# A change to a kernel

A Trainium2 kernel in Tile. Each change is traced through the code before it is run; then its result is given, and at the end why.

## The inputs

From the reference program:

~~~python
D_MODEL = 2048
BATCH = 1
SEQ = 256
DEPTH = 1
DEC_BATCH = 1
DEC_SEQ = 64
PAST_LEN = 128
CHUNK = 64
Q_BLOCK = 128
EPS = 1e-6
NEG = -1e30
N_BRANCH = 4
BRANCH_W = D_MODEL // 4
HEAD_D = 64
H_A = BRANCH_W // HEAD_D
H_B = BRANCH_W // HEAD_D
N_PREV_CHUNKS = 8
B_REACH = N_PREV_CHUNKS * CHUNK
REL_CLIP = 256
H_C = BRANCH_W // (2 * HEAD_D)
T5_BUCKETS = 32
T5_MAX_DIST = 512
H_D = BRANCH_W // HEAD_D
MLA_NOPE = 64
MLA_ROPE = 32
MLA_V = 64
Q_LORA = 3 * D_MODEL // 16
KV_LORA = D_MODEL // 16
ROPE_THETA = 10000.0
MLA_SCALE = (MLA_NOPE + MLA_ROPE) ** -0.5
IN_WIDTHS = (3 * BRANCH_W, 3 * BRANCH_W, 3 * BRANCH_W, Q_LORA + KV_LORA + MLA_ROPE,
             N_BRANCH * BRANCH_W, N_BRANCH * D_MODEL)
D_IN = sum(IN_WIDTHS)
SPLIT_POINTS = tuple(int(c) for c in np.cumsum(IN_WIDTHS)[:-1])
kernel_name = 'hybrid_streaming_encoder_step'
_first_inputs = setup_inputs
_narrow_inputs = setup_inputs
~~~

The reference program's inputs, by name, type and shape:

~~~text
x_prompt: float32 [1, 256, 2048]
x_sample: float32 [1, 64, 2048]
cache_sb_k: float32 [1, 1, 128, 8, 64]
cache_sb_v: float32 [1, 1, 128, 8, 64]
cache_band_k: float32 [1, 1, 128, 8, 64]
cache_band_v: float32 [1, 1, 128, 8, 64]
cache_diff_k: float32 [1, 1, 128, 4, 2, 64]
cache_diff_v: float32 [1, 1, 128, 4, 128]
cache_mla_ckv: float32 [1, 1, 128, 128]
cache_mla_krope: float32 [1, 1, 128, 32]
norm_pre: float32 [1, 2048]
norm_post: float32 [1, 2048]
w_in: float32 [1, 2048, 15392]
band_bias: float32 [1, 513, 8]
t5_table: float32 [32, 4]
diff_lambda: float32 [1, 4, 64]
diff_subln: float32 [1, 128]
mla_q_norm: float32 [1, 384]
mla_w_q_up: float32 [1, 384, 768]
mla_kv_norm: float32 [1, 128]
mla_w_kv_up: float32 [1, 128, 1024]
w_branch: float32 [1, 4, 512, 2048]
w_out: float32 [1, 2048, 2048]
~~~

## The kernel

This version passes the check below. Parts that the changes do not touch are left out, as marked.

~~~python
import math
from contextlib import ExitStack
import numpy as np
import concourse.bass as bass
import concourse.tile as tile
from concourse import mybir
from concourse._compat import with_exitstack
F32 = mybir.dt.float32
F32R = mybir.dt.float32r
AF = mybir.ActivationFunctionType
OP = mybir.AluOpType
AX = mybir.AxisListType
D = 2048
KC = D // 128
SP = 256
SS = 64
T = SP + SS
PAST = 128
EPS = 1e-6
NEG = -1e30
DIN = 15392
COL_A, COL_B, COL_C, COL_D, COL_G, COL_M = 0, 1536, 3072, 4608, 5152, 7200
MLA_SCALE = 96.0 ** -0.5
LAM_INIT = 0.8 - 0.6 * math.exp(-0.0)
NCP = 128
C_TRI, C_MD, C_MS, C_CS, C_OH = 0, 128, 256, 384, 704
NCE = 1088
def make_consts():
    cp = np.zeros((128, NCP), np.float32)
    cp[:, 0:128] = np.eye(128)
    ce = np.zeros((128, NCE), np.float32)
    i = np.arange(128)
    ce[:, C_TRI:C_TRI + 128] = i[:, None] > i[None, :]
    ce[:, C_MD:C_MD + 128] = i[:, None] < i[None, :]
    m = (i[:64, None] < i[None, :64]).astype(np.float32)
    ce[:64, C_MS:C_MS + 64] = m
    ce[:64, C_MS + 64:C_MS + 128] = m
    inv = np.float32(10000.0) ** (-np.arange(0, 32, 2, dtype=np.float32) / np.float32(32))
    pos = np.concatenate([np.arange(SP), PAST + np.arange(SS)]).astype(np.float32)
    ang = pos[None, :] * inv[:, None]
    cos, sin = np.cos(ang), np.sin(ang)
    for b in (0, 64):
        ce[b:b + 64, C_CS:C_CS + T] = np.concatenate([cos, cos, -sin, sin])
    rel = np.arange(384) - 255
    n = np.abs(rel)
    nf = np.maximum(n, 1).astype(np.float32)
    large = 8 + (np.log(nf / np.float32(8)) / np.float32(math.log(64.0)) * np.float32(8)).astype(np.int32)
    bucket = np.where(rel > 0, 16, 0) + np.where(n < 8, n, np.minimum(large, 15))
    ce[bucket, C_OH + np.arange(384)] = 1.0
    return cp, ce
@with_exitstack
def hybrid_streaming_kernel(ctx, tc, ins, outs):
    nc = tc.nc
    ctx.enter_context(tc.manual_schedule())
    PSUM = bass.MemoryType.PSUM
    def flat(ap, spec):
        return ap.rearrange(spec)
    x_p = flat(ins["x_prompt"], "b s d -> (b s) d")
    x_s = flat(ins["x_sample"], "b s d -> (b s) d")
# ... lines 60 to 67 left out
    def rows(ap):
        names = "l b s" + "".join(" d%d" % i for i in range(len(ap.shape) - 3))
        tail = " ".join("d%d" % i for i in range(len(ap.shape) - 3))
        return ap.rearrange(f"{names} -> (l b s) ({tail})")
    O = {k: v if len(v.shape) == 2 else rows(v) for k, v in outs.items() if k not in ("xp", "xs")}
    CKT = {"A": ins["sb_k_t"], "B": ins["band_k_t"], "C": ins["diff_k_t"]}
    CV = {"A": rows(ins["cache_sb_v"]), "B": rows(ins["cache_band_v"]), "C": rows(ins["cache_diff_v"])}
    OUTK = {"A": "o_sb_k_t", "B": "o_band_k_t", "C": "o_diff_k_t"}
    OUTV = {"A": ("sb_v_p", "sb_v_s"), "B": ("band_v_p", "band_v_s"), "C": ("diff_v_p", "diff_v_s")}
    cpool = ctx.enter_context(tc.tile_pool(name="cpool", bufs=1))
    wpool = ctx.enter_context(tc.tile_pool(name="wpool", bufs=1))
    xpool = ctx.enter_context(tc.tile_pool(name="xpool", bufs=1))
    sgpool = ctx.enter_context(tc.tile_pool(name="sgpool", bufs=1))
    dpool = ctx.enter_context(tc.tile_pool(name="dpool", bufs=1, space=bass.MemoryType.DRAM))
    psm = ctx.enter_context(tc.tile_pool(name="psm", bufs=2, space=PSUM))
    psa = ctx.enter_context(tc.tile_pool(name="psa", bufs=4, space=PSUM))
    def att():
        return psa.tile([128, 512], F32, name="att", tag="att", bufs=4)
    ppool_ctx = ExitStack()
    ppool = ppool_ctx.enter_context(tc.tile_pool(name="ppool", bufs=1))
    xt = ppool.tile([128, 3, D], F32, name="xt")
    xf = ppool.tile([128, KC, T], F32, name="xf")
    ident = cpool.tile([128, NCP], F32, name="ident")
    nrm = cpool.tile([128, 40], F32, name="nrm")
    nc.scalar.dma_start(nrm, ins["nrm"])
    npre, npost = nrm[:, 0:16], nrm[:, 16:32]
    def load_x(a, b):
        nc.sync.dma_start(xf[:, a:b, :], ins["x_t"][a * 128:b * 128, :].rearrange("(k p) t -> p k t", p=128))
    eps = cpool.tile([128, 1], F32, name="eps")
    nc.gpsimd.memset(eps, EPS)
    warm = cpool.tile([128, 1], F32, name="warm")
    nc.scalar.activation(warm, eps, AF.Copy)
    ones = cpool.tile([128, 128], F32, name="ones")
    nc.gpsimd.memset(ones, 1.0)
    xhi = xpool.tile([128, KC, T], F32R, name="xhi", tag="xhi")
    xlo = xpool.tile([128, KC, T], F32R, name="xlo", tag="xlo")
    gate = xpool.tile([128, 4, 4, T], F32, name="gate", tag="gate")
    rstat = cpool.tile([128, 8], F32, name="rstat")
    rbc = cpool.tile([128, 2, T], F32, name="rbc")
    def rb(n, i=0, rows=slice(0, 128), cols=slice(0, T)):
        w = cols.stop - cols.start
        r = rbc[rows, i:i + 1, cols]
        return r if n == 1 else r.to_broadcast([rows.stop - rows.start, n, w])
    def scaled(out, ps, n, i=0, rows=slice(0, 128), cols=slice(0, T)):
        nc.vector.tensor_tensor(out, ps, rb(n, i, rows, cols), op=OP.mult)
    NRAW, NHL = 4, 4
    units = []
    def std_unit(src, kn, cols, mm, post=None):
        units.append(dict(src=src, kn=kn, cols=cols, mm=mm, post=post))
    def emit_load(u, parts=((0, 1),)):
        kn, c = u["kn"], u["cols"]
        if "raw" not in u:
            u["raw"] = wpool.tile([128, 1024], F32, name="raw", tag="raw", bufs=NRAW)
        raw = u["raw"][:, :kn * c].rearrange("p (k c) -> p k c", k=kn)
        src = u["src"].rearrange("(k p) c -> p k c", p=128)
        for a, b in parts:
            k0, k1 = (0, kn) if (a, b) == (0, 1) else (a, b)
            nc.sync.dma_start(raw[:, k0:k1, :], src[:, k0:k1, :])
    def split_part(u, k0, k1):
        a, b = k0 * u["cols"], k1 * u["cols"]
        if "hi" not in u:
            u["hi"] = wpool.tile([128, 1024], F32R, name="whi", tag="whi", bufs=NHL)
            u["lo"] = wpool.tile([128, 1024], F32R, name="wlo", tag="wlo", bufs=NHL)
        h, l, raw = u["hi"][:, a:b], u["lo"][:, a:b], u["raw"][:, a:b]
        nc.scalar.activation(h, raw, AF.Copy)
        nc.vector.tensor_tensor(l, raw, h.bitcast(F32), op=OP.subtract)
    def emit_split(u):
        n = u["kn"] * u["cols"]
        hi = wpool.tile([128, 1024], F32R, name="whi", tag="whi", bufs=NHL)
        raw = u["raw"][:, :n]
        if u.get("pack"):
            hl = hi.rearrange("p (k o c) -> p k o c", o=2, c=u["cols"])
            raw = raw.rearrange("p (k c) -> p k c", c=u["cols"])
            nc.scalar.activation(hl[:, :, 0, :], raw, AF.Copy)
            nc.vector.tensor_tensor(hl[:, :, 1, :], raw, hl[:, :, 0, :].bitcast(F32), op=OP.subtract)
            u["hi"] = hi
            return
        lo = wpool.tile([128, 1024], F32R, name="wlo", tag="wlo", bufs=NHL)
        h, l = hi[:, :n], lo[:, :n]
        if u.get("perm"):
            raw = raw.rearrange("p (h t c) -> p t h c", t=2, c=64)
            h = h.rearrange("p (t h c) -> p t h c", t=2, c=64)
            l = l.rearrange("p (t h c) -> p t h c", t=2, c=64)
        nc.scalar.activation(h, raw, AF.Copy)
        nc.vector.tensor_tensor(l, raw, h.bitcast(F32), op=OP.subtract)
        u["hi"], u["lo"] = hi, lo
    def mm3(out, wh, wl, xh, xl, first, last):
        nc.tensor.matmul(out, wh, xh, start=first, stop=False)
        nc.tensor.matmul(out, wh, xl, start=False, stop=False)
        nc.tensor.matmul(out, wl, xh, start=False, stop=last)
    def group(wsrc, r0, c0, KN, xh, xl, post, x0=0, pers=4, cols=256):
        box = {}
        assert pers * cols == 1024
        def mk(j):
            def mm(u):
                if j == 0:
                    box["ps"] = psm.tile([128, 2, 512], F32, name="pm", tag="pm", bufs=2)
                ps = box["ps"]
                h = u["hi"].rearrange("p (k c) -> p k c", c=cols)
                l = u["lo"].rearrange("p (k c) -> p k c", c=cols)
                for kk in range(pers):
                    k = j * pers + kk
                    for m in range(cols // 128):
                        mm3(ps[:, m, :T], h[:, kk, m * 128:(m + 1) * 128], l[:, kk, m * 128:(m + 1) * 128],
                            xh()[:, x0 + k, :], xl()[:, x0 + k, :], k == 0, k == KN - 1)
            return mm
        for j in range(KN // pers):
            last = j == KN // pers - 1
            std_unit(wsrc[r0 + j * pers * 128:r0 + (j + 1) * pers * 128, c0:c0 + cols], pers, cols, mk(j),
                     (lambda: post(box["ps"])) if last else None)
    XH, XL = (lambda: xhi), (lambda: xlo)
    def win(c0, post):
        group(w_in, 0, c0, KC, XH, XL, post)
    later = []
    MAXH, STEPS = 2, 1
    slot = [0]
    def step(gens, active=None, steps=None):
        n = 0
        for g in list(gens if active is None else gens[:active]):
            if g[1] > slot[0] or (steps and n == steps):
                continue
            n += 1
            try:
                w = next(g[0])
                g[1] = slot[0] + (w or 1)
            except StopIteration:
                gens.remove(g)
    class Queue(list):
        def append(self, g):
            super().append([g, 0])
    light, heavy = Queue(), Queue()
    def defer(fn, n=2):
        later.append([slot[0] + n, fn])
    def run_background():
        for e in list(later):
            if e[0] <= slot[0]:
                later.remove(e)
                e[1]()
        step(light)
        step(heavy, 1 if slot[0] <= M["last_q"] else MAXH, STEPS)
    R = {}
    p1_ctx = ExitStack()
    def open_phase1():
        p1 = p1_ctx.enter_context(tc.tile_pool(name="p1", bufs=1))
        R["p1"] = p1
        ce = p1.tile([128, C_OH], F32, name="ce")
        nc.scalar.dma_start(ce, ins["ce"][:, 0:C_OH])
        oh = p1.tile([128, 384], F32, name="oh", tag="bp", bufs=2)
# ... lines 216 to 219 left out
        mdz = p1.tile([128, 256], F32, name="mdz")
# ... lines 221 to 223 left out
        sm = p1.tile([128, 64], F32, name="smallp")
# ... lines 225 to 227 left out
        lv = p1.tile([128, 256], F32, name="lv", tag="lv")
        nc.scalar.dma_start(lv, bass.AP(tensor=dl.tensor, offset=dl.offset, ap=[[0, 128], [1, 256]]))
        R["lv"] = lv
        tab = p1.tile([128, 4], F32, name="tab")
# ... lines 232 to 234 left out
        scr = dpool.tile([128, 12, 384], F32, name="scr")
# ... lines 236 to 239 left out
    def setup_small():
        yield 6
        sm, p1 = R["sm"], R["p1"]
        lv = R["lv"].rearrange("p (a b d) -> p a b d", a=2, b=2)
        pr = p1.tile([128, 2, 64], F32, name="lvp", tag="lvp")
        nc.vector.tensor_tensor(pr, lv[:, :, 0, :], lv[:, :, 1, :], op=OP.mult)
        nc.vector.tensor_reduce(sm[:, 8:10], pr, axis=AX.X, op=OP.add)
        nc.scalar.activation(sm[:, 10:12], sm[:, 8:10], AF.Exp)
        nc.vector.tensor_tensor(sm[:, 12:13], sm[:, 11:12], sm[:, 10:11], op=OP.subtract)
        nc.vector.tensor_scalar(sm[:, 13:14], sm[:, 12:13], -LAM_INIT, None, op0=OP.add)
        nc.vector.memset(sm[:, 14:15], 1.0)
        nc.vector.tensor_copy(sm[64:128, 14:15], sm[64:128, 13:14])
        nc.vector.tensor_scalar(sm[:, 15:16], sm[:, 4:5], 1.0 - LAM_INIT, None, op0=OP.mult)
        yield
        ps = att()
        nc.tensor.matmul(ps[0:4, :384], R["tab"], R["oh"], start=True, stop=True)
        t5 = p1.tile([4, 384], F32, name="t5", tag="t0", bufs=2)
        nc.vector.tensor_copy(t5, ps[0:4, :384])
        t5d = dpool.tile([4, 384], F32, name="t5d")
# ... lines 259 to 262 left out
    def toeplitz(dst, h, c0, n, r=128):
        s = R["scr"][0, h]
        nc.gpsimd.dma_start(dst, bass.AP(tensor=s.tensor, offset=s.offset + 127 + c0,
                                         ap=[[12 * 384 - 1, r], [1, n]]))
    def load_bias(heads):
        p1 = R["p1"]
        bp = p1.tile([128, 2, 256], F32, name="bp", tag="bp", bufs=2)
        bs = p1.tile([128, 192], F32, name="bs", tag="bs", bufs=2)
        for j, h in enumerate(heads):
            toeplitz(bp[:, j, :], h, 0, 256)
        for j in range(2):
            h = heads[j % len(heads)]
            toeplitz(bs[64 * j:64 * j + 64, 0:64], h, 128, 64, 64)
            toeplitz(bs[64 * j:64 * j + 64, 64:192], h, 0, 128, 64)
        for j in range(len(heads)):
            nc.gpsimd.memset(bp[0:64, j, 192:256], NEG)
        return bp, bs
    def copy_on(i, out, in_):
        if i % 2 == 0:
            nc.vector.tensor_copy(out, in_)
        else:
            nc.scalar.activation(out, in_, AF.Copy)
    def qblk(q, p):
        return q[:, p, 256:384]
    def softmax_front(S, SSp, bias, bsamp, scale, z, mx, st):
        for j in range(2):
            b = bias[j]
            nc.vector.tensor_tensor_reduce(z[:, j * 384:j * 384 + 128], S[j][:, 0:128], b[:, 128:256], scale, -3e38,
                                           OP.add, OP.max, mx[:, 2 * j:2 * j + 1])
            nc.vector.tensor_tensor_reduce(z[:, j * 384 + 128:j * 384 + 384], S[j][:, 128:384], b, scale, -3e38,
                                           OP.add, OP.max, mx[:, 2 * j + 1:2 * j + 2])
        nc.vector.tensor_tensor_reduce(z[:, 768:960], SSp[:, 0:192], bsamp, scale, -3e38,
                                       OP.add, OP.max, mx[:, 4:5])
        nc.vector.tensor_scalar(mx[:, 5:10], mx[:, 0:5], -1.0, None, op0=OP.mult)
        for c, (a, b) in enumerate(BLK):
            nc.scalar.activation(z[:, a:b], z[:, a:b], AF.Exp, bias=mx[:, 5 + c:6 + c], accum_out=st[:, c:c + 1])
    BLK = ((0, 128), (128, 384), (384, 512), (512, 768), (768, 960))
    def pv64(z1, v, vc, n, p, first_use):
# ... lines 301 to 305 left out
                nc.tensor.matmul(o[64 * j:64 * j + 64, dst[0]:dst[1]], v[:, blk, vc + 64 * j:vc + 64 * j + 64],
                                 z1[:, j * 384 + src:j * 384 + src + w], start=blk == 0, stop=blk == 1)
        for j in range(2):
            nc.tensor.matmul(o[64 * j:64 * j + 64, 256:320], v[:, 2, vc + 64 * j:vc + 64 * j + 64],
                             z1[:, 768 + 64 * j:832 + 64 * j], start=True, stop=False)
        for j in range(2):
            nc.tensor.matmul(o[64 * j:64 * j + 64, 256:320], v[:, 3, vc + 64 * j:vc + 64 * j + 64],
                             z1[:, 896 + 64 * j:960 + 64 * j], start=False, stop=True)
        put(n, p, o[:, :T])
    done = {}
    def put(n, m, o):
        if done.get(("g", n, m)):
            nc.vector.tensor_tensor(gate[:, n, m, :], o, gate[:, n, m, :], op=OP.mult)
        else:
            nc.scalar.activation(gate[:, n, m, :], o, AF.Copy)
        done[("o", n, m)] = True
    def gate_post(n, m0):
        def post(ps):
            s = R["p1"].tile([128, 2, T], F32, name="sg1", tag="rt", bufs=1)
            scaled(s, ps[:, :, :T], 2)
            fresh = not done.get(("o", n, m0)) and not done.get(("o", n, m0 + 1))
            if fresh:
                nc.scalar.activation(gate[:, n, m0:m0 + 2, :], s, AF.Silu)
            else:
                nc.scalar.activation(s, s, AF.Silu)
            for i in range(2):
                m = m0 + i
                if done.get(("o", n, m)):
                    nc.vector.tensor_tensor(gate[:, n, m, :], gate[:, n, m, :], s[:, i, :], op=OP.mult)
                elif not fresh:
                    nc.vector.tensor_copy(gate[:, n, m, :], s[:, i, :])
                done[("g", n, m)] = True
        return post
    def transposes_pt(z):
        p1 = R["p1"]
        zt = p1.tile([128, 1024], F32, name="zt", tag="t1", bufs=2)
        for j in range(2):
            tp = att()
            for b in range(3):
                nc.tensor.transpose(tp[:, b * 128:(b + 1) * 128], z[:, j * 384 + b * 128:j * 384 + (b + 1) * 128], ident)
            copy_on(j, zt[:, j * 384:(j + 1) * 384], tp[:, :384])
        tp = att()
        nc.tensor.transpose(tp[:, 0:128], z[:, 832:960], ident)
        nc.tensor.transpose(tp[:, 128:256], z[:, 768:896], ident)
        copy_on(1, zt[:, 768:1024], tp[:, 0:256])
        return zt
    def attn_softmax(kind, n, hf, p, q, k, v, bias_heads=None):
        p1 = R["p1"]
        if kind == "D":
            yield 2
        if bias_heads is not None:
            bp, bsamp = load_bias(bias_heads)
            bias = [bp[:, 0], bp[:, 1 if len(bias_heads) > 1 else 0]]
        else:
            bias = [R["mdz"]] * 2
            bsamp = R["mdz"][:, 0:192]
        z = p1.tile([128, 1024], F32, name="z", tag="t0", bufs=2)
        mx = p1.tile([128, 16], F32, name="mx", tag="mx", bufs=4)
        st = p1.tile([128, 16], F32, name="st", tag="st", bufs=4)
        S = [att(), att()]
        SSp = att()
        if kind == "D":
# ... lines 368 to 371 left out
            for j in range(2):
                nc.tensor.matmul(SSp[64 * j:64 * j + 64, 0:192], q[:, 2 * p + j, 256:320], k[:, j, 256:448],
                                 start=True, stop=True)
            scale = MLA_SCALE
        else:
            for j in range(2):
                nc.tensor.matmul(S[j][:, 0:128], q[:, p, j * 384:j * 384 + 128], k[:, p, 0:128], start=True, stop=True)
                nc.tensor.matmul(S[j][:, 128:384], q[:, p, j * 384 + 128:j * 384 + 256], k[:, p, 0:256],
                                 start=True, stop=True)
            nc.tensor.matmul(SSp[:, 0:192], qblk(q, p), k[:, p, 256:448], start=True, stop=True)
            scale = 1.0
        softmax_front(S, SSp, bias, bsamp, scale, z, mx, st)
        yield 2
        rs = st[:, 8:13]
        nc.vector.reciprocal(rs, st[:, 0:5])
        if kind != "C":
            for c, (a, b) in enumerate(BLK):
                nc.vector.tensor_scalar(z[:, a:b], z[:, a:b], rs[:, c:c + 1], None, op0=OP.mult)
            yield 2
            zt = transposes_pt(z)
            yield 2
            pv64(zt, v, p * 128, n, 2 * hf + p, False)
            return
        sm = R["sm"]
        nc.vector.tensor_scalar(st[:, 13:15], rs[:, 2:4], sm[:, 13:14], None, op0=OP.mult)
        nc.vector.tensor_tensor(st[:, 15:16], rs[:, 4:5], sm[:, 14:15], op=OP.mult)
        for c in range(2):
            a, b = BLK[c]
            nc.vector.tensor_scalar(z[:, a:b], z[:, a:b], rs[:, c:c + 1], None, op0=OP.mult)
            nc.vector.scalar_tensor_tensor(z[:, a:b], z[:, 384 + a:384 + b], st[:, 13 + c:14 + c], z[:, a:b],
                                           op0=OP.mult, op1=OP.add)
        nc.vector.tensor_scalar(z[:, 768:960], z[:, 768:960], st[:, 15:16], None, op0=OP.mult)
        yield 2
        zt = p1.tile([128, 1024], F32, name="zt", tag="t1", bufs=2)
        tp = att()
# ... lines 407 to 412 left out
        copy_on(1, zt[:, 768:1024], tp[:, 0:256])
        yield 2
        o = att()
        vh = v[:, :, p * 128:(p + 1) * 128]
# ... lines 417 to 420 left out
        oc = p1.tile([128, 2, T], F32, name="oc", tag="t2", bufs=2)
        nc.scalar.activation(oc[:, 0, :], o[:, :T], AF.Copy)
        nc.vector.tensor_tensor(oc[:, 0, 256:320], oc[:, 0, 256:320], o[:, 320:384], op=OP.add)
        nc.scalar.activation(oc[:, 1, :], oc[:, 0, :], AF.Square)
        yield 2
        rs = rnorm_front([oc[:, 1, :]], 128)
        yield 2
        r = rnorm_back(rs)
        nc.vector.scalar_tensor_tensor(oc[:, 0, :], oc[:, 0, :], sm[:, 15:16], r, op0=OP.mult, op1=OP.mult)
        put(n, 2 * hf + p, oc[:, 0, :])
    def rnorm_front(sq, n):
        ps = att()
        rs = R["p1"].tile([128, 8], F32, name="rs", tag="rs", bufs=4)
        for t, a in enumerate((0, 128, 192)):
            for k, s in enumerate(sq):
                nc.tensor.matmul(ps[:, 2 * t:2 * t + 2], s[:, a:a + 128], ones[:, 0:2], start=k == 0, stop=k == len(sq) - 1)
        nc.scalar.activation(rs[:, 0:6], ps[:, 0:6], AF.Sqrt, bias=eps, scale=1.0 / n)
        nc.vector.reciprocal(rs[:, 0:6], rs[:, 0:6])
        return rs
    def rnorm_back(rs):
        ps = att()
        for t, a in enumerate((0, 128, 192)):
            nc.tensor.transpose(ps[:, a:a + 128], rs[:, 2 * t:2 * t + 1].to_broadcast([128, 128]), ident)
        return ps[:, :T]
    def attn_stick(n, hf, p, q, k, v):
        p1 = R["p1"]
        t0 = p1.tile([128, 1024], F32, name="a0", tag="t0", bufs=2)
        t1 = p1.tile([128, 1024], F32, name="a1", tag="t1", bufs=2)
        t2 = p1.tile([128, 1024], F32, name="a2", tag="t2", bufs=2)
        S = [att(), att(), att()]
        for j in range(2):
            nc.tensor.matmul(S[j][:, 0:256], k[:, p, 0:128], q[:, p, j * 384:j * 384 + 256], start=True, stop=True)
            nc.tensor.matmul(S[j][:, 256:384], k[:, p, 128:256], q[:, p, j * 384 + 128:j * 384 + 256],
                             start=True, stop=True)
        nc.tensor.matmul(S[2][:, 0:128], k[:, p, 320:448], qblk(q, p), start=True, stop=True)
        nc.tensor.matmul(S[2][:, 128:256], k[:, p, 256:384], qblk(q, p), start=True, stop=True)
        rg = ((0, 384), (384, 768), (768, 1024))
        for s, (a, b) in zip(S, rg):
            nc.scalar.activation(t0[:, a:b], s[:, :b - a], AF.Abs)
            nc.vector.tensor_scalar(t1[:, a:b], s[:, :b - a], 0.0, None, op0=OP.min)
            nc.scalar.activation(t2[:, a:b], s[:, :b - a], AF.Relu)
        nc.scalar.activation(t0, t0, AF.Exp, scale=-1.0)
        nc.scalar.activation(t0, t0, AF.Ln, bias=1.0)
        yield 2
        nc.vector.tensor_tensor(t2, t2, t0, op=OP.add)
        nc.vector.tensor_tensor(t1, t1, t0, op=OP.subtract)
        def mask(t):
            d = t[:, 0:768].rearrange("p (j b c) -> p j b c", j=2, b=3)[:, :, 0:3:2, :]
            md = R["ce"][:, C_MD:C_MD + 128].rearrange("p (j b c) -> p j b c", j=1, b=1).to_broadcast([128, 2, 2, 128])
            nc.vector.tensor_tensor(d, d, md, op=OP.mult)
            nc.vector.tensor_tensor(t[:, 896:1024], t[:, 896:1024], R["ce"][:, C_MS:C_MS + 128], op=OP.mult)
        mask(t2)
        yield 2
        L = [att(), att(), att()]
        tri = R["tri"]
        for j in range(2):
            a = j * 384
            nc.tensor.matmul(L[j][:, 0:256], tri, t2[:, a:a + 256], start=True, stop=False)
            nc.tensor.matmul(L[j][:, 128:256], ones, t2[:, a + 256:a + 384], start=False, stop=True)
            nc.tensor.matmul(L[j][:, 256:384], tri, t2[:, a + 256:a + 384], start=True, stop=True)
        nc.tensor.matmul(L[2][:, 0:128], tri, t2[:, 768:896], start=True, stop=False)
        nc.tensor.matmul(L[2][:, 0:128], ones, t2[:, 896:1024], start=False, stop=True)
        nc.tensor.matmul(L[2][:, 128:256], tri, t2[:, 896:1024], start=True, stop=True)
        for s, (a, b) in zip(L, rg):
            nc.vector.tensor_tensor(t1[:, a:b], t1[:, a:b], s[:, :b - a], op=OP.subtract)
        nc.scalar.activation(t1, t1, AF.Exp)
        yield 2
        mask(t1)
        yield 2
        pv64(t1, v, p * 128, n, 2 * hf + p, False)
    def half_branch(kind, n, hf, col):
        H = {}
        def post_q(ps):
            p1 = R["p1"]
            q = p1.tile([128, 2, 640], F32, name="q", tag="q", bufs=3)
            nc.gpsimd.memset(q[64:128, :, 0:320], 0.0)
            nc.gpsimd.memset(q[0:64, :, 320:640], 0.0)
            h0, h1 = slice(0, 64), slice(64, 128)
            scaled(q[0:64, :, 0:320], ps[0:64, :, :T], 2, 1, h0)
            scaled(q[64:128, :, 384:640], ps[64:128, :, 0:256], 2, 1, h1, slice(0, 256))
            scaled(q[64:128, :, 320:384], ps[64:128, :, 256:320], 2, 1, h1, slice(256, 320))
            H["q"] = q
        def post_k(ps):
            p1 = R["p1"]
            k = p1.tile([128, 2, 448], F32, name="k", tag="k", bufs=5)
            H["k"] = k
            scaled(k[:, :, 0:320], ps[:, :, :T], 2)
            f = slice(hf * 256, hf * 256 + 256)
            nc.gpsimd.dma_start(k[:, :, 320:448], CKT[kind][f, :].rearrange("(a p) t -> p a t", p=128))
            defer(lambda: nc.sync.dma_start(O[OUTK[kind]][f, :].rearrange("(a p) t -> p a t", p=128), k[:, :, 0:320]))
        def post_v(ps):
            p1 = R["p1"]
            vt = p1.tile([128, 2, T], F32, name="vt", tag="vt", bufs=1)
            nc.scalar.activation(vt, ps[:, :, :T], AF.Copy)
            v = p1.tile([128, 4, 256], F32, name="v", tag="v", bufs=3)
            H["v"] = v
            nc.gpsimd.memset(v[64:128, 3, :], 0.0)
            nc.gpsimd.dma_start(v[:, 2, :], CV[kind][:, hf * 256:hf * 256 + 256])
            light.append(v_prep(vt))
        def v_prep(vt):
            v = H["v"]
            yield 2
            tp = att()
            for b in range(2):
                for p in range(2):
                    nc.tensor.transpose(tp[:, b * 256 + p * 128:b * 256 + p * 128 + 128], vt[:, p, b * 128:(b + 1) * 128],
                                        ident)
            ts = att()
            for p in range(2):
                nc.tensor.transpose(ts[0:64, p * 128:(p + 1) * 128], vt[:, p, 256:320], ident)
            for b in range(2):
                nc.scalar.activation(v[:, b, :], tp[:, b * 256:(b + 1) * 256], AF.Copy, scale=rstat[:, 3 + b:4 + b])
            nc.scalar.activation(v[0:64, 3, :], ts[0:64, 0:256], AF.Copy, scale=rstat[0:64, 5:6])
            c0 = hf * 256
            def store():
                nc.sync.dma_start(O[OUTV[kind][0]][:, c0:c0 + 256].rearrange("(t p) c -> p t c", p=128), v[:, 0:2, :])
                r0 = 64 if kind == "B" else 0
                nc.sync.dma_start(O[OUTV[kind][1]][r0:r0 + 64, c0:c0 + 256], v[0:64, 3, :])
            defer(store)
            for p in range(2):
                if kind == "A":
                    heavy.append(attn_stick(n, hf, p, H["q"], H["k"], v))
                elif kind == "B":
                    heavy.append(attn_softmax("B", n, hf, p, H["q"], H["k"], v, [4 * hf + 2 * p, 4 * hf + 2 * p + 1]))
                else:
                    heavy.append(attn_softmax("C", n, hf, p, H["q"], H["k"], v, [8 + 2 * hf + p]))
        return [lambda: win(col + hf * 256, post_q), lambda: win(col + 512 + hf * 256, post_k),
                lambda: win(col + 1024 + hf * 256, post_v)]
    M = {}
    def post_d1(ps):
        p1 = R["p1"]
        M["qd"] = p1.tile([128, 3, T], F32, name="qd", tag="t0", bufs=2)
        M["kvd"] = p1.tile([128, 3, T], F32, name="kvd", tag="t1", bufs=2)
        scaled(M["kvd"][:, 0:1, :], ps[:, 1:2, :T], 1)
        scaled(M["qd"][:, 2:3, :], ps[:, 0:1, :T], 1)
        nc.scalar.activation(M["kvd"][:, 1, :], M["kvd"][:, 0, :], AF.Square)
        M["pc"] = p1.tile([128, 128], F32, name="pc", tag="pc")
        nc.gpsimd.dma_start(M["pc"], ins["ckv_t"])
        M["kr"] = sgpool.tile([96, 448], F32, name="kr", tag="sg", bufs=4)
        nc.gpsimd.dma_start(M["kr"][64:96, T:448], ins["krope_t"])
        light.append(kv_norm())
    def kv_norm():
        p1 = R["p1"]
# ... lines 564 to 569 left out
        M["ch"] = sgpool.tile([128, 448], F32R, name="ch", tag="sg", bufs=4)
        M["cl"] = sgpool.tile([128, 448], F32R, name="cl", tag="sg", bufs=4)
# ... lines 572 to 576 left out
    def post_d0(ps):
        p1 = R["p1"]
        qd = M["qd"]
        scaled(qd[:, 0:2, :], ps[:, :, :T], 2)
        sq = p1.tile([128, 3, T], F32, name="sq", tag="t2", bufs=2)
        nc.scalar.activation(sq, qd, AF.Square)
        M["sq"] = sq
        light.append(q_norm())
    def q_norm():
        p1 = R["p1"]
# ... lines 587 to 591 left out
        M["qh"] = p1.tile([128, 3, T], F32R, name="qh", tag="t1", bufs=2)
        M["ql"] = p1.tile([128, 3, T], F32R, name="ql", tag="t2", bufs=2)
# ... lines 594 to 598 left out
    def krope_units():
        box = {}
        def mk(j):
            def mm(u):
                if j == 0:
                    box["ps"] = psm.tile([128, 2, 512], F32, name="pm", tag="pm", bufs=2)
                h = u["hi"].rearrange("p (k c) -> p k c", c=128)
                ps = box["ps"][:, 0, :T]
                for kk in range(8):
                    k = 8 * j + kk
                    nc.tensor.matmul(ps, h[:, kk, :], xhi[:, k, :], start=k == 0, stop=False)
                    nc.tensor.matmul(ps, h[:, kk, :], xlo[:, k, :], start=False, stop=k == 15)
            return mm
        def post():
            p1, ps, ce, kr = R["p1"], box["ps"], R["ce"], M["kr"]
            ka = p1.tile([96, 2, T], F32, name="ka", tag="rt", bufs=1)
            nc.scalar.activation(ka[0:64, 0, :], ps[64:128, 0, :T], AF.Copy)
            nc.vector.tensor_tensor(ka[0:64, 0, :], ka[0:64, 0, :], ps[0:64, 0, :T], op=OP.add)
            nc.vector.tensor_tensor(ka[0:64, 0, :], ka[0:64, 0, :], rbc[0:64, 0, :], op=OP.mult)
            nc.vector.tensor_tensor(kr[64:96, 0:T], ka[0:32, 0, :], ce[0:32, C_CS:C_CS + T], op=OP.mult)
            nc.vector.tensor_tensor(ka[64:96, 1, :], ka[32:64, 0, :], ce[32:64, C_CS:C_CS + T], op=OP.mult)
            nc.vector.tensor_tensor(kr[64:96, 0:T], kr[64:96, 0:T], ka[64:96, 1, :], op=OP.add)
            defer(lambda: nc.sync.dma_start(O["o_krope_t"], kr[64:96, 0:T]))
# ... lines 622 to 624 left out
    def kv_unit(hf):
        def mm(u):
# ... lines 627 to 629 left out
            ps = psm.tile([128, 2, 512], F32, name="pm", tag="pm", bufs=2)
# ... lines 631 to 633 left out
            v = p1.tile([128, 4, 256], F32, name="v", tag="v", bufs=3)
# ... lines 635 to 637 left out
            TT = ((0, 128, 0), (128, 128, 1), (320, 128, 2), (256, 64, 3))
# ... lines 639 to 642 left out
            for i in range(2):
                k = p1.tile([96, 2, 448], F32, name="kd", tag="k", bufs=5)
# ... lines 645 to 649 left out
            for i in range(2):
                nc.vector.tensor_copy(M["k", 2 * hf + i][64:96],
                                      M["kr"][64:96].rearrange("p (o c) -> p o c", o=1).to_broadcast([32, 2, 448]))
        units.append(dict(src=w_kvup[:, hf * 512:(hf + 1) * 512], kn=1, cols=512, mm=mm, post=None, perm=True))
    def q_unit(p):
        box = {}
        def mm(u):
            h = u["hi"][:, :768].rearrange("p (k c) -> p k c", c=256)
            l = u["lo"][:, :768].rearrange("p (k c) -> p k c", c=256)
            ps = psm.tile([128, 2, 512], F32, name="pm", tag="pm", bufs=2)
            box["ps"] = ps
            for j in range(2):
                for k in range(3):
                    mm3(ps[:, j, :T], h[:, k, j * 128:(j + 1) * 128], l[:, k, j * 128:(j + 1) * 128],
                        M["qh"][:, k, :], M["ql"][:, k, :], k == 0, k == 2)
        def post():
            p1, ps, ce = R["p1"], box["ps"], R["ce"]
            if p % 2 == 0:
                M["q"] = p1.tile([96, 4, T], F32, name="qm", tag="q", bufs=3)
            q = M["q"]
            i = 2 * (p % 2)
            c = ce[64:96, C_CS:C_CS + T].rearrange("p (o c) -> p o c", o=1).to_broadcast([32, 2, T])
            s = ce[96:128, C_CS:C_CS + T].rearrange("p (o c) -> p o c", o=1).to_broadcast([32, 2, T])
            t = p1.tile([96, 2, T], F32, name="rt", tag="rt", bufs=1)
            nc.scalar.activation(q[0:64, i:i + 2, :], ps[0:64, :, :T], AF.Copy)
            nc.vector.tensor_tensor(q[64:96, i:i + 2, :], ps[64:96, :, :T], c, op=OP.mult)
            nc.vector.tensor_tensor(t[64:96], ps[96:128, :, :T], s, op=OP.mult)
            nc.vector.tensor_tensor(q[64:96, i:i + 2, :], q[64:96, i:i + 2, :], t[64:96], op=OP.add)
            heavy.append(attn_softmax("D", 3, p // 2, p % 2, q, M["k", p], M["v", p // 2]))
        units.append(dict(src=w_qup[:, p * 256:(p + 1) * 256], kn=3, cols=256, mm=mm, post=post))
    win(COL_D + 256, post_d1)
    win(COL_D, post_d0)
    krope_units()
    def gates(n, m):
        win(COL_G + n * 512 + m * 256, gate_post(n, 2 * m))
# ... lines 685 to 695 left out
    q_unit(3)
    M["last_q"] = len(units)
    for f in half_branch("A", 0, 1, COL_A) + half_branch("B", 1, 0, COL_B):
        f()
# ... lines 700 to 705 left out
    gates(1, 0)
    for f in half_branch("C", 2, 1, COL_C):
        f()
    gates(1, 1)
    for m in range(2):
        gates(2, m)
    n_phase1 = len(units)
    P2 = {}
    p2_ctx = ExitStack()
    SG = {}
    def merge_post(n):
        def post(ps):
            s = sgpool.tile([128, 2, T], F32, name="sg", tag="sg", bufs=4)
            scaled(s, ps[:, :, :T], 2)
            nc.scalar.activation(s, s, AF.Sigmoid)
            SG[n] = s
        return post
    def open_phase2():
        while light or heavy or later:
            slot[0] += 1
            run_background()
        p1_ctx.close()
        pool = p2_ctx.enter_context(tc.tile_pool(name="p2", bufs=1))
        P2["ghi"] = pool.tile([128, 16, T], F32R, name="ghi")
        P2["glo"] = pool.tile([128, 16, T], F32R, name="glo")
        P2["yhi"] = pool.tile([128, 16, T], F32R, name="yhi")
        P2["ylo"] = pool.tile([128, 16, T], F32R, name="ylo")
        P2["pool"] = pool
    def split_gated(n):
        def fn():
            g = gate[:, n]
            h, l = P2["ghi"][:, 4 * n:4 * n + 4, :], P2["glo"][:, 4 * n:4 * n + 4, :]
            for m in range(4):
                nc.scalar.activation(h[:, m], g[:, m], AF.Copy)
                nc.vector.tensor_tensor(l[:, m], g[:, m], h[:, m].bitcast(F32), op=OP.subtract)
        return fn
    def branch_post(i, n, dp):
        def post(ps):
            if "scr" not in P2:
                P2["scr"] = xpool.tile([128, 4936], F32, name="scr2", tag="gate")
                P2["n"] = 0
            scr = P2["scr"]
            def part(c):
                return scr[:, 2048 + c * 640:2688 + c * 640].rearrange("p (a t) -> p a t", a=2)
            if i == 0:
                P2["acc"] = part(dp % 2)
                nc.vector.tensor_tensor(P2["acc"], ps[:, :, :T], SG[n], op=OP.mult)
                return
            acc = P2["acc"]
            P2["n"] += 1
            t = part(2 + P2["n"] % 2)
            nc.vector.tensor_tensor(t, ps[:, :, :T], SG[n], op=OP.mult)
            nc.vector.tensor_tensor(acc, acc, t, op=OP.add)
            if i == 3:
                yh, yl = P2["yhi"][:, 2 * dp:2 * dp + 2, :], P2["ylo"][:, 2 * dp:2 * dp + 2, :]
                nc.scalar.activation(yh, acc, AF.Copy)
                nc.vector.tensor_tensor(yl, acc, yh.bitcast(F32), op=OP.subtract)
        return post
    GH, GL = (lambda: P2["ghi"]), (lambda: P2["glo"])
    order = (3, 0, 1, 2)
    pre = {}
    for dp in range(8):
        def branch(i, n):
            group(w_br, n * 512, dp * 256, 4, GH, GL, branch_post(i, n, dp), x0=4 * n)
        if dp == 0:
            for n in order:
                win(COL_M + n * D, merge_post(n))
            base = len(units) - 4
            for i in range(4):
                pre[base + i] = ([open_phase2] if i == 0 else []) + [split_gated(order[i])]
            for i, n in enumerate(order):
                branch(i, n)
        else:
            for i, n in enumerate(order):
                win(COL_M + n * D + dp * 256, merge_post(n))
                branch(i, n)
    E = {}
    def open_phase3():
        ytp = xpool.tile([128, 2, D], F32, name="ytp", tag="xhi")
        xrp = xpool.tile([128, 2, D], F32, name="xrp", tag="xlo")
        gs = P2["scr"][:, 0:2048].rearrange("p (a c) -> p a c", a=2)
        E["y"], E["ys"] = ytp, gs[:, 0]
        E["x"], E["xs"] = xrp, gs[:, 1]
        nc.sync.dma_start(xrp, x_p.rearrange("(t p) d -> p t d", p=128))
        for h in range(2):
            nc.sync.dma_start(gs[64 * h:64 * h + 64, 1], x_s[:, h * 1024:(h + 1) * 1024])
        E["acc"] = P2["scr"][:, 4608:4928]
        E["fin"] = P2["scr"][:, 4928:4936]
    def out_post(e, n):
        def post(ps):
            buf = P2["scr"][:, 2048 + (e // 2 % 2) * 1280:3328 + (e // 2 % 2) * 1280].rearrange("p (a t) -> p a t", a=4)
            y, sq = buf[:, 0:n], buf[:, 2:2 + n]
            yg = sgpool.tile([128, 2, T], F32, name="yg", tag="sg", bufs=4)
            nc.scalar.activation(y, ps[:, 0:n, :T], AF.Copy)
            for i in range(n):
                nc.vector.tensor_scalar(yg[:, i, :], y[:, i, :], npost[:, e + i:e + i + 1], None, op0=OP.mult)
            nc.scalar.activation(sq, y, AF.Square)
            if e == 0:
                nc.vector.tensor_copy(E["acc"], sq[:, 0, :])
            for i in range(1 if e == 0 else 0, n):
                nc.vector.tensor_tensor(E["acc"], E["acc"], sq[:, i, :], op=OP.add)
            if e == 12:
                nc.scalar.activation(E["fin"][:, 6:7], eps, AF.Sqrt)
            def tr():
                for t in range(2):
                    tp = att()
                    for i in range(n):
                        nc.tensor.transpose(tp[:, i * 128:(i + 1) * 128], yg[:, i, t * 128:(t + 1) * 128], ident)
                    nc.scalar.activation(E["y"][:, t, e * 128:(e + n) * 128], tp[:, 0:n * 128], AF.Copy)
                tp = att()
                for i in range(n):
                    nc.tensor.transpose(tp[0:64, i * 128:(i + 1) * 128], yg[:, i, 256:320], ident)
                r, c = (0, e) if e < 8 else (64, e - 8)
                nc.scalar.activation(E["ys"][r:r + 64, c * 128:(c + n) * 128], tp[0:64, 0:n * 128], AF.Copy)
            E["tr"] = tr
            if e + n < 16:
                def gen():
                    yield
                    tr()
                light.append(gen())
        return post
    YH, YL = (lambda: P2["yhi"]), (lambda: P2["ylo"])
    pre[len(units)] = [open_phase3]
    for g in range(7):
        group(w_out, 0, g * 256, KC, YH, YL, out_post(2 * g, 2))
    for e in (14, 15):
        group(w_out, 0, e * 128, KC, YH, YL, out_post(e, 1), pers=8, cols=128)
    load_x(0, 2)
    emit_load(units[0], ((0, 2),))
    load_x(2, 4)
    emit_load(units[0], ((2, 4),))
    load_x(4, 8)
    emit_load(units[1])
    nc.sync.dma_start(ident, ins["cp"])
    load_x(8, 12)
    emit_load(units[2])
    load_x(12, 16)
    junk = [ppool.tile([128, D], F32, name=f"junk{i}") for i in range(2)]
    TN = ((0, 128), (1, 128), (2, 64))
    def x_chunk(a, b):
        for k in range(a, b):
            nc.scalar.activation(xhi[:, k, :], xf[:, k, :], AF.Copy, scale=npre[:, k:k + 1])
            nc.vector.scalar_tensor_tensor(xlo[:, k, :], xf[:, k, :], npre[:, k:k + 1], xhi[:, k, :].bitcast(F32),
                                           op0=OP.mult, op1=OP.subtract)
    def load_xt(t):
        n = TN[t][1]
        nc.sync.dma_start(xt[:n, t, :], x_p[t * 128:(t + 1) * 128, :] if t < 2 else x_s)
    def x_stat(t):
        n = TN[t][1]
        if t == 1:
            nc.vector.scalar_tensor_tensor(junk[1], xt[:, t, :], 1.0, xt[:, t, :], op0=OP.mult, op1=OP.mult,
                                           accum_out=rstat[:, t:t + 1])
        else:
            nc.scalar.activation(junk[0][:n], xt[:n, t, :], AF.Square, accum_out=rstat[:n, t:t + 1])
    def x_rms():
        nc.scalar.activation(rstat[:, 3:5], rstat[:, 0:2], AF.Sqrt, bias=eps, scale=1.0 / D)
        nc.scalar.activation(rstat[0:64, 5:6], rstat[0:64, 2:3], AF.Sqrt, bias=eps[0:64], scale=1.0 / D)
        nc.vector.reciprocal(rstat[:, 3:5], rstat[:, 3:5])
        nc.vector.reciprocal(rstat[0:64, 5:6], rstat[0:64, 5:6])
    def x_rbc():
        tp = att()
        for t, n in TN:
            nc.tensor.transpose(tp[:, t * 128:t * 128 + n], rstat[:n, 3 + t:4 + t].to_broadcast([n, 128]), ident[:n, :n])
        nc.scalar.activation(rbc[:, 0, :], tp[:, :T], AF.Copy)
        nc.vector.tensor_scalar(rbc[:, 1, :], tp[:, :T], 0.125, None, op0=OP.mult)
        ppool_ctx.close()
        open_phase1()
        light.append(setup_small())
        nc.gpsimd.dma_start(O["o_band_k_past"], rows(ins["cache_band_k"])[64:128, :])
        nc.gpsimd.dma_start(O["band_v_s"][0:64, :], CV["B"][64:128, :])
    early = {0: [lambda: load_xt(0), lambda: x_chunk(8, 12)], 1: [lambda: load_xt(1), lambda: x_chunk(12, 16)],
             2: [lambda: load_xt(2)], 4: [lambda: x_stat(0)], 5: [lambda: x_stat(1), lambda: x_stat(2)], 6: [x_rms]}
    late = {7: x_rbc}
    late_post = {3: 7}
    AHEAD = NHL - 1
    x_chunk(0, 2)
    split_part(units[0], 0, 2)
    x_chunk(2, 4)
    split_part(units[0], 2, 4)
    x_chunk(4, 8)
    for i in range(1, AHEAD):
        emit_split(units[i])
    for i, u in enumerate(units):
        slot[0] = i
        if i + NRAW - 1 < len(units):
            emit_load(units[i + NRAW - 1])
        for fn in pre.get(i, ()):
            fn()
        for fn in early.get(i, ()):
            fn()
        if i + AHEAD < len(units):
            emit_split(units[i + AHEAD])
        if i in late:
            late[i]()
        run_background()
        u["mm"](u)
        for j, at in late_post.items():
            if at == i:
                units[j]["post"]()
        if u["post"] and i not in late_post:
            u["post"]()
    E["tr"]()
# ... lines 908 to 911 left out
    for h in range(2):
        nc.tensor.matmul(ps[64 * h:64 * h + 64, 4:6], acc[:, 256:320], ones[:, 0:2], start=True, stop=True)
    nc.scalar.activation(fin[:, 0:6], ps[:, 0:6], AF.Sqrt, bias=eps, scale=1.0 / D)
    nc.vector.reciprocal(fin[:, 0:6], fin[:, 0:6])
    for t in range(2):
        for a, b in (((0, 512), (512, 1024), (1024, 2048)) if t == 0 else ((0, 1024), (1024, 2048))):
            y = E["y"][:, t, a:b]
            nc.vector.scalar_tensor_tensor(y, y, fin[:, 2 * t:2 * t + 1], E["x"][:, t, a:b], op0=OP.mult, op1=OP.add)
            nc.sync.dma_start(o_xp[t * 128:(t + 1) * 128, a:b], y)
    for c in range(2):
        a, b = c * 512, (c + 1) * 512
        y = E["ys"][:, a:b]
        nc.vector.scalar_tensor_tensor(y, y, fin[:, 4:5], E["xs"][:, a:b], op0=OP.mult, op1=OP.add)
        for h in range(2):
            nc.sync.dma_start(o_xs[:, h * 1024 + a:h * 1024 + b], y[64 * h:64 * h + 64])
    p2_ctx.close()
_INS = ["x_prompt", "x_sample", "cache_sb_v", "cache_band_k", "cache_band_v", "cache_diff_v",
        "w_in", "t5_table",
        "diff_lambda", "mla_w_kv_up", "w_branch", "w_out"]
_OUTS = [("xp", (1, SP, D)), ("xs", (1, SS, D)),
# ... lines 932 to 935 left out
def kernel(**inputs):
# ... lines 937 to 955 left out
    for n, a in arrays.items():
        feed[f"in_{n}"] = a
        ins[n] = nc.dram_tensor(f"in_{n}", a.shape, mybir.dt.from_np(a.dtype), kind="ExternalInput").ap()
    for n, s in _OUTS:
        outs[n] = nc.dram_tensor(f"out_{n}", s, F32, kind="ExternalOutput").ap()
# ... lines 961 to 964 left out
    def token_major(a, shape):
        a = np.ascontiguousarray(a.T)
        return a[:SP].reshape(1, 1, SP, *shape), a[SP:].reshape(1, 1, SS, *shape)
# ... lines 968 to 976 left out
~~~

## The check

Each version is built for the chip and then run in the instruction-level simulator with its race detector on. The run must end, and the outputs must be finite and agree with the reference within bounds. A version can fail by a data race, a semaphore race, a deadlock, NaN or inf, wrong values, a read of memory that it has not written, or a refusal by the build. The simulator fills memory that was never written with NaN and refuses most reads of bytes that still belong to an earlier tile. Tile gives a tile its slot at its first write; tiles of one tag take their slots in the order in which the code first writes them, while other ready work may be reordered; a deadlock over slots is found when the kernel is built. The race detector takes semaphore waits and drains, with what follows from them, as order. Queue order serves between TensorE's matmuls and transposes, except in the row-tile case below; on another engine it does not order a compute instruction's write after an earlier compute instruction's read, whatever the distance. It also counts as data races, when nothing orders them, two engines on one PSUM bank and 32-partition quadrant, reads included; two matmuls from different row tiles of one tiling mode into one bank and quadrant; and two Pool instructions in which different Q7 cores both read or both write the same 16 partitions, the cores being counted from each operand's start partition. A wait on an engine's compute instruction covers its earlier compute instructions. Most reads of SBUF or PSUM bytes last written under another tensor's name are refused, padding included.

## Change 1, to the kernel above

~~~diff
--- before.py
+++ after.py
@@ -23,6 +23,7 @@
 MLA_SCALE = 96.0 ** -0.5
 LAM_INIT = 0.8 - 0.6 * math.exp(-0.0)
 NCP = 128
+TRACE = True
 C_TRI, C_MD, C_MS, C_CS, C_OH = 0, 128, 256, 384, 704
 NCE = 1088
 def make_consts():
@@ -192,6 +193,8 @@
                 g[1] = slot[0] + (w or 1)
             except StopIteration:
                 gens.remove(g)
+                if TRACE and active:
+                    print("slot", slot[0], "pair done; waiting", len(gens), "units", len(units))
     class Queue(list):
         def append(self, g):
             super().append([g, 0])
@@ -321,20 +324,23 @@
         done[("o", n, m)] = True
     def gate_post(n, m0):
         def post(ps):
-            s = R["p1"].tile([128, 2, T], F32, name="sg1", tag="rt", bufs=1)
+            s = R["p1"].tile([128, 2, T], F32, name="sg1", tag="vt", bufs=1)
             scaled(s, ps[:, :, :T], 2)
             fresh = not done.get(("o", n, m0)) and not done.get(("o", n, m0 + 1))
+            nc.scalar.activation(gate[:, n, m0:m0 + 2, :] if fresh else s, s, AF.Silu)
             if fresh:
-                nc.scalar.activation(gate[:, n, m0:m0 + 2, :], s, AF.Silu)
-            else:
-                nc.scalar.activation(s, s, AF.Silu)
-            for i in range(2):
-                m = m0 + i
-                if done.get(("o", n, m)):
-                    nc.vector.tensor_tensor(gate[:, n, m, :], gate[:, n, m, :], s[:, i, :], op=OP.mult)
-                elif not fresh:
-                    nc.vector.tensor_copy(gate[:, n, m, :], s[:, i, :])
-                done[("g", n, m)] = True
+                done[("g", n, m0)] = done[("g", n, m0 + 1)] = True
+                return
+            def mul():
+                yield 1
+                for i in range(2):
+                    m = m0 + i
+                    if done.get(("o", n, m)):
+                        nc.vector.tensor_tensor(gate[:, n, m, :], gate[:, n, m, :], s[:, i, :], op=OP.mult)
+                    else:
+                        nc.vector.tensor_copy(gate[:, n, m, :], s[:, i, :])
+                    done[("g", n, m)] = True
+            light.append(mul())
         return post
     def transposes_pt(z):
         p1 = R["p1"]
@@ -456,14 +462,16 @@
         nc.tensor.matmul(S[2][:, 128:256], k[:, p, 256:384], qblk(q, p), start=True, stop=True)
         rg = ((0, 384), (384, 768), (768, 1024))
         for s, (a, b) in zip(S, rg):
-            nc.scalar.activation(t0[:, a:b], s[:, :b - a], AF.Abs)
-            nc.vector.tensor_scalar(t1[:, a:b], s[:, :b - a], 0.0, None, op0=OP.min)
             nc.scalar.activation(t2[:, a:b], s[:, :b - a], AF.Relu)
+            nc.scalar.activation(t1[:, a:b], s[:, :b - a], AF.Relu, scale=-1.0)
+        yield 1
+        nc.vector.tensor_tensor(t0, t1, t2, op=OP.add)
+        nc.scalar.preload_act_table_set("natural_log_exp_and_others")
         nc.scalar.activation(t0, t0, AF.Exp, scale=-1.0)
         nc.scalar.activation(t0, t0, AF.Ln, bias=1.0)
         yield 2
         nc.vector.tensor_tensor(t2, t2, t0, op=OP.add)
-        nc.vector.tensor_tensor(t1, t1, t0, op=OP.subtract)
+        nc.vector.tensor_tensor(t1, t1, t0, op=OP.add)
         def mask(t):
             d = t[:, 0:768].rearrange("p (j b c) -> p j b c", j=2, b=3)[:, :, 0:3:2, :]
             md = R["ce"][:, C_MD:C_MD + 128].rearrange("p (j b c) -> p j b c", j=1, b=1).to_broadcast([128, 2, 2, 128])
@@ -482,8 +490,8 @@
         nc.tensor.matmul(L[2][:, 0:128], ones, t2[:, 896:1024], start=False, stop=True)
         nc.tensor.matmul(L[2][:, 128:256], tri, t2[:, 896:1024], start=True, stop=True)
         for s, (a, b) in zip(L, rg):
-            nc.vector.tensor_tensor(t1[:, a:b], t1[:, a:b], s[:, :b - a], op=OP.subtract)
-        nc.scalar.activation(t1, t1, AF.Exp)
+            nc.vector.tensor_tensor(t1[:, a:b], t1[:, a:b], s[:, :b - a], op=OP.add)
+        nc.scalar.activation(t1, t1, AF.Exp, scale=-1.0)
         yield 2
         mask(t1)
         yield 2
@@ -721,6 +729,8 @@
             SG[n] = s
         return post
     def open_phase2():
+        if TRACE:
+            print("leftover", len(light), len(heavy), len(later))
         while light or heavy or later:
             slot[0] += 1
             run_background()
@@ -874,9 +884,9 @@
         nc.gpsimd.dma_start(O["o_band_k_past"], rows(ins["cache_band_k"])[64:128, :])
         nc.gpsimd.dma_start(O["band_v_s"][0:64, :], CV["B"][64:128, :])
     early = {0: [lambda: load_xt(0), lambda: x_chunk(8, 12)], 1: [lambda: load_xt(1), lambda: x_chunk(12, 16)],
-             2: [lambda: load_xt(2)], 4: [lambda: x_stat(0)], 5: [lambda: x_stat(1), lambda: x_stat(2)], 6: [x_rms]}
-    late = {7: x_rbc}
-    late_post = {3: 7}
+             2: [lambda: load_xt(2)], 3: [lambda: x_stat(0)], 4: [lambda: x_stat(1), lambda: x_stat(2)], 5: [x_rms]}
+    late = {6: x_rbc}
+    late_post = {3: 6}
     AHEAD = NHL - 1
     x_chunk(0, 2)
     split_part(units[0], 0, 2)
~~~

### Trace

1. The diff, hunk by hunk.
- `TRACE = True` and two `print` calls: Python at build time, no instruction.
- `gate_post`: `sg1` [128, 2, 320] fp32 moves from tag `rt` to tag `vt` (bufs=1, pool `p1`). In the non-fresh case the multiply or copy into `gate` moves into a generator `mul()` on `light`, together with `done[("g", n, m)]`.
- `attn_stick` front: Abs and the VectorE `min` are removed. Two ScalarE Relu read `S` (tag `att`). New: `yield 1`, the add `t0 = t1 + t2`, and `preload_act_table_set`. The sign of `t1` flips.
- `attn_stick` back: `t1` adds `L`, and Exp gets `scale=-1.0`.
- `early`, `late`, `late_post`: the statistics, `x_rbc` and the post of unit 3 come one slot earlier.

2. Prints. `active` is None for `light` and 1 or 2 for `heavy`; `units` is defined. They emit nothing to the chip.

3. Arithmetic of `attn_stick`, for a score s.
- Before: t0 = ln(1+exp(-|s|)), t2 = relu(s)+t0, t1 = min(s,0)-t0-L, then exp.
- After: t1 = relu(-s), so t1+t2 = |s| and t0 is the same. t1 becomes relu(-s)+t0+L, and exp(-t1) = exp(min(s,0)-t0-L). The two are identical.
- `rg` covers 0..1024 for t1 and t2, so the whole-tile add reads only written bytes, and it writes all of t0 before Exp.
- Only ScalarE reads `S` now, and every read is traced before `yield 1`, so no `att` bank is held across the yield.
- The set name is a shipped one: the Trainium skill, "ScalarE: Activation LUTs", lists it as holding exp and ln. Whether the builder offers this method, the Trainium skill does not say.

4. First writes in tags `t0`, `t1`, `t2` (bufs=2). Does t0's first write, one step later, close a slot cycle?
- `step(heavy, ..., STEPS)` advances one generator per slot, with up to two active after `last_q`.
- Two sticks X, Y: slot s, X writes t2, t1; s+1, X writes t0; s+2, Y writes t2, t1; s+3, X resumes. Each tag holds two tiles in two slots.
- Stick X beside a softmax B: B holds `z` (t0) and `zt` (t1); X holds one of each. Two again.
- A third generator enters only when one is removed, after its `pv64` is traced, so its tiles' last reads precede the newcomer's first writes.
- `t5` (tag t0) is written two steps after `yield 6`, around slot 13, and `qd` at slot 6; the lines that release `qd` in `q_norm` are left out. Both shift by at most one slot, well ahead of any stick.

5. The earlier start.
- Slot 3: `x_stat(0)` reads `xt[:, 0]`, loaded in slot 0. Slot 4: `x_stat(1)`, `x_stat(2)` read loads of slots 1 and 2. Slot 5: `x_rms` reads `rstat[:, 0:2]` and `rstat[0:64, 2]`, all written.
- Slot 6: `late[6]` runs `x_rbc` before `run_background`, writes `rbc`, and opens `p1`. After `mm(6)` comes `post_d1`, which needs `R["p1"]` and `rbc`; both exist.
- PSUM `pm` (bufs=2): units 0–3 hold slot A until `post_d1` at slot 6; units 4–7 hold B; the krope unit 8 takes A after its release.
- `post_d0` at slot 7 reads `M["qd"]`, made in slot 6. `x_chunk(12, 16)` in slot 1 is the last read of `xf`, before `ppool_ctx.close()`.
- `kv_norm` now starts at slot 7 rather than 8, so its results are ready sooner for the units that use them.

6. Tag `vt` shared by `vt` and `sg1`, one slot, both 2×320×4 = 2560 bytes per partition, so the pool does not grow. Can one be written while the other still has untraced readers?
- `post_v` at slot i writes `vt`. `v_prep` reaches `yield 2` at i+1 and traces all six transposes at i+3, in `run_background`.
- The next group's post falls at i+4: `gates(1, 1)` directly follows the C value group. Its `scaled(s, ...)` is traced after the transposes, so the release precedes it.
- Non-fresh `gate_post` at slot i: `mul` yields at i+1 and runs at i+2. The next four-unit group posts at i+4. `gates(1, 0)` is followed by q, k, v groups, twelve slots to the next `vt`.
- `gates(1, 1)`, `gates(2, 0)`, `gates(2, 1)`: writes at i, i+4, i+8, `mul` reads at i+2 and i+6; the last is fresh and is read only in its own post, at i+8. No overlap.
- The unit order in lines 685–695 and 700–705 is left out; every user of this tag is a `win` group of four units.

7. Does the deferred `mul` break the `done` protocol? Take non-fresh with `("o", n, m0)` set and `("o", n, m0+1)` not set.
- `put(n, m0+1)` at i+1: `("g")` is unset, so it copies o into `gate` and sets `("o")`; `mul` at i+2 multiplies by `s`. The product is right.
- `put` at i+2: `step(light)` precedes `step(heavy)`, so `mul` copies `s` and sets `("g")`, then `put` multiplies. Right as well.
- Fresh: Silu writes both halves and sets both flags at once.
- `mul` takes `n`, `m0`, `s` from its own closure. Its VectorE read of `s` follows the in-place Silu through tile dependencies.

8. The last gate against phase 2. With N = `n_phase1`, `gates(2, 1)` posts at N-1; the last C pair's first `put` comes at N at the earliest, so this post is fresh and no `mul` follows. Sixteen merge units follow, `base` = N+12, and `open_phase2` drains `light`, `heavy`, `later` before `p1_ctx.close()` and `split_gated`. So `gate` is complete before it is split.

9. Longer sticks shift the heavy queue. Do tags `q` (3), `k` (5), `v` (3) run out?
- A stick took steps at 0, 2, 4, 6, 8; now 0, 1, 3, 5, 7, 9. One more slot each, four sticks, at most about four slots of lag.
- A half-branch gives a new q, k, v every 12 slots. Its pair finishes about 3+12 slots after `post_v` with two active. A new `q` needs any one of the three `q` slots free; the tile three back is about 36 slots old.
- Before `last_q` only one generator is active, so the A0 pair and four D heads queue serially; this is the tightest place. If a first write on VectorE were traced before the reads that free its slot, the build could find a cycle. The positions lie in lines 685–695, so the margin cannot be counted.

10. Weighing. The rewrite is algebraically exact, the statistics keep their order, and the `done` flags give the product in each interleaving. The riskiest new access is `scaled(s, ...)` into the single `vt` slot after `post_v`; it is closed by `yield 2` in `v_prep`, which traces the transposes at i+3, one slot before. A slot deadlock from the added lag is possible but not shown, and a refusal of the preload ranks below it. The forecast is a pass.

Verdict before the run: it passes the check (chance of passing: 69 in 100).

### Result

The version passed the check.

## Why change 1 passed

A near version deadlocked:

~~~text
DeadlockException: Deadlock detected!
Tile rt_1295 (needed by I-1298, InstTensorTensor from kernel.py::684) is waiting for a slot of tag 'rt' (without tag= or offset=, a tile's tag is its name) of pool 'p1' (bufs=1); all of that tag's slots are held by sg1_1266.
Tile raw_1455 (needed by I-1456, InstDMACopy from kernel.py::126) is waiting for a slot of tag 'raw' (without tag= or offset=, a tile's tag is its name) of pool 'wpool' (bufs=4); all of that tag's slots are held by raw_1300, raw_1333, raw_1386, raw_1416.
[cut]
~~~

From that version to this one:

~~~diff
--- before.py
+++ after.py
@@ -325,5 +325,5 @@
     def gate_post(n, m0):
         def post(ps):
-            s = R["p1"].tile([128, 2, T], F32, name="sg1", tag="rt", bufs=1)
+            s = R["p1"].tile([128, 2, T], F32, name="sg1", tag="vt", bufs=1)
             scaled(s, ps[:, :, :T], 2)
             fresh = not done.get(("o", n, m0)) and not done.get(("o", n, m0 + 1))
~~~

The change stretches the life of `sg1`: in the non-fresh case its last reads move into `mul()`, which passes `yield 1` at post+1 and reads `s` at post+2. The rule, from the check: a tile takes its slot at its first write, and with `bufs=1` the holder's reads must be able to finish first.

On tag `rt` this fails. `q_unit`'s post writes `t` (name `rt`) on VectorE, and a q unit is a single unit, so its post can fall one slot after a gate post. The message shows `rt_1295`, needed by the TensorTensor I-1298, waiting for the slot held by `sg1_1266`. A fresh `sg1` is last read by the Silu inside its own post, so the only reads that can still be untraced are `mul`'s VectorE instructions, which come after I-1298 in code order. The wait of `raw_1455` is likely a consequence. The build found this, so no program existed. In the original kernel `sg1` on `rt` was safe because all its reads were traced inside the post.

The line `name="sg1", tag="vt", bufs=1` keeps it right. The printed users of `vt` are posts of four-unit `win` groups, at least four slots apart. `mul` reads at +2, and `v_prep` transposes at +3 in `run_background`, before the post at +4. The chip was not run.

The trace in hindsight. The forecast was right. Step 6 decided it: reads at +2 and +3 against posts four slots apart. It did not ask why `sg1` had to leave `rt`.

Step 4's "s+2, Y writes t2, t1" holds: X yields 1 at s and takes s+1, so Y starts at s+2. Its release of `qd` rested on left-out `q_norm` lines. Step 9 miscounts in "four D heads": `H_D` is 8, and each of the four D generators handles a pair of heads. Step 6's "twelve slots to the next `vt`" recounts correctly (3×4). Steps 6 and 9 rested partly on the left-out unit order. The pass settles both open doubts: the preload builds, and the stick lag exhausts no `q`, `k` or `v` slot.

To carry over. When a change defers a tile's last read into a generator or later slot, list every other tile of that `bufs=1` tag and check that none is first written between the producer and the deferred read; single-unit posts are the closest neighbours.
